# A change to a kernel

A Trainium2 kernel in Tile. Each change is traced through the code before it is run; then its result is given, and at the end why.

## The inputs

From the reference program:

~~~python
D_MODEL = 2048
BATCH = 1
SEQ = 1024
DEPTH = 1
MIX_WIDTH = D_MODEL
DA_HEADS = 8
DA_HEAD_DIM = 64
DA_WIDTH = DA_HEADS * 2 * DA_HEAD_DIM
GDN_HEADS = 8
GDN_HEAD_DIM = 128
GDN_WIDTH = GDN_HEADS * GDN_HEAD_DIM
CONV_K = 4
GDN_CHUNK = 64
Q_BLOCK = 128
REL_BUCKETS = 32
REL_MAX_DIST = 128
RMS_EPS = 1e-6
NEG_INF = -1e30
IN_COLS = 4 * DA_WIDTH + 4 * GDN_WIDTH + 2 * GDN_HEADS
kernel_name = "hymba_diffattn_gdn_hybrid"
_drawn_inputs = setup_inputs
def setup_inputs(seed: int = 0) -> dict:
    key = jax.random.key(seed)
    ks = jax.random.split(key, 16)
    f32 = jnp.float32
    x = jax.random.normal(ks[0], (BATCH, SEQ, D_MODEL), f32)
    norm_w = 1.0 + 0.02 * jax.random.normal(ks[1], (DEPTH, D_MODEL), f32)
    w_in = jax.random.normal(ks[2], (DEPTH, D_MODEL, IN_COLS), f32) * (D_MODEL ** -0.5)
    w_out = jax.random.normal(ks[3], (DEPTH, MIX_WIDTH, D_MODEL), f32) * (MIX_WIDTH ** -0.5)
    lambda_q1 = 0.1 * jax.random.normal(ks[4], (DEPTH, DA_HEAD_DIM), f32)
    lambda_k1 = 0.1 * jax.random.normal(ks[5], (DEPTH, DA_HEAD_DIM), f32)
    lambda_q2 = 0.1 * jax.random.normal(ks[6], (DEPTH, DA_HEAD_DIM), f32)
    lambda_k2 = 0.1 * jax.random.normal(ks[7], (DEPTH, DA_HEAD_DIM), f32)
    da_subln_w = 1.0 + 0.02 * jax.random.normal(ks[8], (DEPTH, 2 * DA_HEAD_DIM), f32)
    rel_bias = 0.5 * jax.random.normal(ks[9], (REL_BUCKETS, DA_HEADS), f32)
    conv_w = jax.random.normal(ks[10], (DEPTH, CONV_K, 3 * GDN_WIDTH), f32) * (CONV_K ** -0.5)
    a_log = jnp.log(jax.random.uniform(ks[11], (DEPTH, GDN_HEADS), f32, 1.0, 16.0))
    dt_bias = 0.1 * jax.random.normal(ks[12], (DEPTH, GDN_HEADS), f32)
    gdn_norm_w = 1.0 + 0.02 * jax.random.normal(ks[13], (DEPTH, GDN_HEAD_DIM), f32)
    final_norm_w = 1.0 + 0.02 * jax.random.normal(ks[14], (D_MODEL,), f32)
    return {"x": x, "norm_w": norm_w, "w_in": w_in, "w_out": w_out,
            "lambda_q1": lambda_q1, "lambda_k1": lambda_k1, "lambda_q2": lambda_q2, "lambda_k2": lambda_k2,
            "da_subln_w": da_subln_w, "rel_bias": rel_bias, "conv_w": conv_w, "a_log": a_log,
            "dt_bias": dt_bias, "gdn_norm_w": gdn_norm_w, "final_norm_w": final_norm_w}
def setup_inputs(seed=0):
    import zlib
    import numpy as np
    out = dict(_drawn_inputs(seed))
    spreads = {}
    factors = {'norm_w': 3.085,
     'lambda_k1': 5.876,
     'lambda_q2': 6.25,
     'da_subln_w': 8.0,
     'dt_bias': 8.0,
     'gdn_norm_w': 8.0,
     'final_norm_w': 2.785}
    for name, (base, spread) in spreads.items():
        noise = np.random.default_rng([zlib.crc32(name.encode()), seed]).standard_normal(out[name].shape)
        drawn = base * np.exp(spread * noise) if base else spread * noise
        out[name] = __import__('jax').numpy.asarray(drawn.astype(out[name].dtype))
    for name, factor in factors.items():
        out[name] = (out[name] * factor).astype(out[name].dtype)
    return out
~~~

## The kernel

This version passes the check below. Parts that the changes do not touch are left out, as marked.

~~~python
import math
from contextlib import ExitStack
import numpy as np
import concourse.bass as bass
import concourse.tile as tile
from concourse import mybir
from concourse.masks import make_identity
from concourse._compat import with_exitstack
F32 = mybir.dt.float32
F32R = mybir.dt.float32r
F16 = mybir.dt.float16
BF16 = mybir.dt.bfloat16
# ... lines 13 to 19 left out
D = 2048
H = 8
P = 128
NT = T // P
ND = D // P
NH = ND // 2
# ... lines 26 to 50 left out
blocked = set()
def parts_of(name, block):
    if name not in blocked:
        return [name]
    if isinstance(block, int):
        block = block,
    return [f"{name}@{i}" for i in (range(4) if block is None else block)]
class Op:
    def __init__(self, eng, name, fn, args, kw):
        block = kw.pop("block", None)
# ... lines 61 to 64 left out
        self.ins = [k for v in self.aps for k in parts_of(v.name, block)]
        self.psum = {v.name for v in self.aps if v.space == PSUM}
        self.outs = parts_of(self.out.name, block)
        if isinstance(kw.get("accum_out"), bass.AP):
            self.outs.append(kw["accum_out"].name)
    def cost(self):
# ... lines 71 to 81 left out
        if self.eng == "dve":
            if self.name == "tensor_reduce":
                n = free_len(kw["in_"])
            if self.name in ("tensor_copy", "tensor_scalar", "memset") and all(i.space != PSUM for i in self.aps):
# ... lines 86 to 98 left out
class Choice:
    def __init__(self, *ops, lean=0.0):
        self.ops, self.lean = ops, lean
# ... lines 102 to 111 left out
class Copy:
# ... lines 113 to 116 left out
class Lane:
    def __init__(self, name):
        self.name, self.tasks, self.head = name, [], None
    def push(self, task):
        self.tasks.append(task)
    def advance(self):
        moved = False
        while self.tasks:
            if self.head is not None:
# ... lines 126 to 134 left out
class Planner:
    def __init__(self, tc, lanes):
        self.tc, self.nc = tc, tc.nc
        self.free = dict(pe=0.0, act=0.0, dve=0.0, pool=0.0, queue=0.0, dma=0.0)
        self.wr, self.rd, self.base, self.after = {}, {}, {}, {}
        self.pending, self.nw, self.nr = [], {}, {}
        self.lanes = [Lane(n) for n in lanes]
        self.gone = 0.0
# ... lines 143 to 149 left out
    def touch(self, name):
        name = name.partition("@")[0]
        if name in self.after:
            prev, base = self.after[name]
            if prev is not None:
# ... lines 155 to 164 left out
            del self.after[name]
# ... lines 166 to 175 left out
    def ready(self, op):
        return max(self.free[op.eng], self.due(op))
    def due(self, op):
        t = 0.0
        if op.eng in SELF:
            name, lo, hi, end = self.recent.get(op.eng, ("", 0, 0, 0.0))
            for v in op.aps:
                if v.name == name:
                    a, b = span(v)
                    if a <= hi and lo <= b:
# ... lines 186 to 198 left out
    def pick(self, op):
# ... lines 200 to 202 left out
        for o in op.ops:
            t = self.ready(o)
            end = t + o.cost() + (op.lean if o is op.ops[0] else 0.0)
            if best is None or end < best[2]:
                best = o, t, end
        return best[:2]
    def do(self, op):
# ... lines 210 to 212 left out
        if LOG is not None:
            LOG.append((op.eng, op.name, t0, t1, op.line, t0 - self.free[op.eng], op.ins, op.outs))
        self.free[op.eng] = t1
# ... lines 216 to 222 left out
    def dma(self, out, in_):
        self.pending.append(Copy(out, in_))
        self.nw[out.name] = self.nw.get(out.name, 0) + 1
        self.nr[in_.name] = self.nr.get(in_.name, 0) + 1
    def dma_ready(self, d):
# ... lines 228 to 230 left out
        return max(self.free["queue"], self.ring[0], self.freed(o, "dma"), self.seen(self.wr.get(i, {}), "dma"),
                   self.seen(self.wr.get(o, {}), "dma"), self.seen(self.rd.get(o, {}), "dma"))
    def start(self, d):
# ... lines 234 to 240 left out
        self.free["queue"] = t0 + q
        size = free_len(d.out) * d.out.shape[0] * 4
        t1 = max(t0 + q + 0.65, self.free["dma"]) + max(size / 360e3, 0.05)
        if LOG is not None:
            LOG.append(("dma", o, t0, t1, 0, i, (), ()))
        self.free["dma"] = t1
# ... lines 247 to 251 left out
    def run(self, stop):
        while True:
            while any([lane.advance() for lane in self.lanes]):
# ... lines 255 to 258 left out
            for k, d in enumerate(self.pending):
# ... lines 260 to 267 left out
            busy = 0.0 if busy > self.free["pe"] + margin else self.free["pe"] + 0.2
            for lane in self.lanes:
                if isinstance(lane.head, (Op, Choice)):
# ... lines 271 to 275 left out
            if best is None:
                raise RuntimeError("every lane waits: " + str([(n.name, n.head) for n in self.lanes]))
            self.now = max(self.now, at)
            if isinstance(best, Copy):
# ... lines 280 to 283 left out
class Pool:
    def __init__(self, plan, stack, base=None, **kw):
# ... lines 286 to 288 left out
        self.base = plan.gone if base is None else base
        stack.callback(self.close)
    def tile(self, shape, dt, name, bufs=1):
        h = self.hist.setdefault(name, [])
        t = self.pool.tile(shape, dt, name=name, bufs=bufs)
        self.plan.after[t.name] = (h[-bufs] if len(h) >= bufs else None, {"": self.base})
        h.append(t.name)
        return t
    def close(self):
        plan = self.plan
        for h in self.hist.values():
            for k in h:
                while plan.nw.get(k) or plan.nr.get(k):
                    plan.start(next(d for d in plan.pending if k in (d.out.name, d.in_.name)))
                plan.gone = max(plan.gone, plan.last(k))
ORDER = (("A11", "B11"), ("S2", "T2"), ("S3", "T3"), ("S1", "T1"), ("A12", "B21"), ("A22", "T4"), ("S4", "B22"))
ENGINES = ("PE", "Activation", "DVE", "Pool", "SP")
@with_exitstack
def hybrid_trunk(ctx: ExitStack, tc: tile.TileContext, a, out):
    nc = tc.nc
    plan = Planner(tc, ("drain", "follow", "outputs", "weights", "tails", "keys", "lead", "products"))
    drain, follow, outputs, weights_, tails, keys, lead, main = plan.lanes
    pe, act, dve, pool = plan.engines
    dma = plan.dma
    cst = Pool(plan, ctx, name="cst", bufs=1)
    dram = Pool(plan, ctx, name="dram", bufs=1, space=DRAM)
    def scratch(name, shape):
        return dram.tile(shape, F32, name)
    def small(name, shape, dt=F32):
        return cst.tile(shape, dt, name)
    ident = small("ident", [P, P])
    make_identity(nc, ident)
    ones = small("ones", [P, P])
    mhalf = small("mhalf", [P, NT])
    for t, v in ((ones, 1.0), (mhalf, -0.5)):
        plan.do(pool.memset(t, v))
    gdn_w = small("gdn_w", [P, 1])
    sub_w = small("sub_w", [P, 1])
    w_in, w_out = a["w_in"][0], a["w_out"][0]
    x = a["x"][0]
    w_v = w_in.rearrange("(a p) c -> p a c", p=P)
    kd = [scratch(f"kd{h}", [P, T]) for h in range(H)]
    ed = [scratch(f"ed{h}", [P, NT, P]) for h in range(H)]
    u12d = [scratch(f"u12d{h}", [64, NT, 64]) for h in range(H)]
    khd = [scratch(f"khd{h}", [P, NT, P]) for h in range(H)]
    n12d = [scratch(f"n12d{h}", [64, NT, 64]) for h in range(H)]
    ad = scratch("ad", [H, NT, 2, 64, 64])
    ud = scratch("ud", [H, NT, 2, 64, 64])
    td = scratch("td", [H, NT, 2, 64, 64])
    grow = scratch("grow", [H * NT, P])
    mixed = [scratch(f"mixed{i}", [P, H, T]) for i in range(2)]
    qd = [scratch(f"qd{h}", [P, 3, T]) for h in range(H)]
    kdh = [scratch(f"kdh{h}", [P, T]) for h in range(H)]
    kdl = [scratch(f"kdl{h}", [P, T]) for h in range(H)]
    vdh = [scratch(f"vdh{h}", [P, NT, P]) for h in range(H)]
    vdl = [scratch(f"vdl{h}", [P, NT, P]) for h in range(H)]
    gd = [scratch(f"gd{h}", [P, T]) for h in range(H)]
    zd = [scratch(f"zd{h}", [P, T]) for h in range(H)]
    bvec = [scratch(f"bvec{h}", [P, VPITCH]) for h in range(H)]
    done = set()
    box = {}
    def when(*keys):
        return lambda: all(k in done for k in keys)
    def junk(n):
        return cst.tile([P, D // 2], BF16, "jkw")[:, :n]
    def silu2(y, th):
        yield act.activation(th, y, AF.Tanh, scale=0.5)
        yield dve.scalar_tensor_tensor(out=y, in0=th, scalar=1.0, in1=y, op0=ALU.add, op1=ALU.mult)
    def split(hi, lo, src, lean=None):
        yield act.activation(hi, src, AF.Copy)
        ops = [e.tensor_tensor(out=lo, in0=src, in1=f32(hi), op=ALU.subtract) for e in (dve, pool)]
        yield ops[0] if lean is None else Choice(*ops, lean=lean)
    right = ctx.enter_context(ExitStack())
    ph1 = ctx.enter_context(ExitStack())
    def rpool(stack, name):
        return Pool(plan, stack, name=name, bufs=1, side="right", reuse_waits="tile")
    hp = Pool(plan, ph1, name="hp", bufs=1)
    wp = Pool(plan, ph1, name="wp", bufs=1)
    hb = {n: (hp.tile([P, NH, 512], F16, f"{n}h"), hp.tile([P, NH, 512], F16, f"{n}l"))
          for n in ("B11", "T2", "T3", "T1", "B21", "T4", "B22")}
    blocked.clear()
    blocked.update(t.name for pair in hb.values() for t in pair)
    ps = Pool(plan, ctx, name="ps", bufs=1, space=PSUM)
    BANKS = 4
    def bank():
        return ps.tile([P, 512], F32, "bank", BANKS)
    def wide():
        return ps.tile([P, 512], F32, "prod", 2)
    side_free = [True]
    def side_bank():
        yield lambda: side_free[0]
        side_free[0] = False
        return ps.tile([P, 512], F32, "side")
    def side_done():
        side_free[0] = True
    def pow2_floor(dst, src):
        yield pool.tensor_tensor(out=dst, in0=src, in1=mhalf[:, :free_len(dst)], op=ALU.pow)
        yield dve.tensor_scalar(out=dst.bitcast(I32), in0=dst.bitcast(I32), scalar1=0x7F800000, scalar2=None,
                                op0=ALU.bitwise_and)
# ... lines 388 to 394 stand in the diff
        half_d = [slice(k * (D // 2), (k + 1) * (D // 2)) for k in range(2)]
        def load(m):
            if m >= 4:
# ... lines 398 to 411 stand in the diff
        yield dve.tensor_reduce(out=nmx[:, 0:1], in_=nw16, axis=AX.X, op=ALU.max)
        yield dve.tensor_reduce(out=nmx[:, 1:2], in_=nw16, axis=AX.X, op=ALU.min, negate=True)
        yield dve.tensor_tensor(out=nmx[:, 0:1], in0=nmx[:, 0:1], in1=nmx[:, 1:2], op=ALU.max)
        pt = wide()
        yield pe.transpose(out=pt[:1, :P], in_=nmx[:, 0:1], identity=ident)
        big = xs.tile([1, 1], F32, "big")
        yield dve.tensor_reduce(out=big, in_=pt[:1, :P], axis=AX.X, op=ALU.max)
        yield dve.tensor_scalar(out=big, in0=big, scalar1=1e-18, scalar2=2.0 ** -7, op0=ALU.max, op1=ALU.mult)
        yield dve.tensor_tensor(out=big, in0=big, in1=big, op=ALU.mult)
        yield pe.matmul(pt[:, :1], ones[:1], big, start=True, stop=True)
        hsq = xs.tile([P, 1], F32, "hsq")
        yield dve.tensor_copy(hsq, pt[:, :1])
        hsc = xs.tile([P, 1], F32, "hsc")
        yield from pow2_floor(hsc, hsq)
        yield dve.reciprocal(hun, hsc)
# ... lines 427 to 432 stand in the diff
                    yield act.activation(junk(D // 2), xt[tb][:, sl], AF.Square, accum_out=ss[:, k:k + 1])
                ms = xs.tile([P, 1], F32, "ms", 2)
                yield dve.tensor_tensor(out=ms, in0=ss[:, 0:1], in1=ss[:, 1:2], op=ALU.add)
                yield dve.tensor_scalar(out=ms, in0=ms, scalar1=1.0 / D, scalar2=EPS, op0=ALU.mult, op1=ALU.add)
                r = rs[tb] = xs.tile([P, 1], F32, "rs", 4)
                yield pool.tensor_tensor(out=r, in0=ms, in1=mhalf[:, 0:1], op=ALU.pow)
                yield pool.tensor_tensor(out=r, in0=r, in1=hsc, op=ALU.mult)
            for k, sl in enumerate(half_d):
                for tb in pair:
# ... lines 442 to 551 stand in the diff
        yield from pow2_floor(abs_, f2)
        yield act.activation(abst[:, :, :16], abw, AF.Copy, scale=abs_)
        yield dve.scalar_tensor_tensor(out=abst[:, :, 16:], in0=abw, scalar=abs_, in1=abst[:, :, :16],
# ... lines 555 to 561 stand in the diff
            yield when(("cols", i))
            cs = slice(i * P, (i + 1) * P)
            for m, (n, g, r) in enumerate(NARROW):
                bh, bl = hb[n]
                c0 = (r * 4 + i) * 32
                for k in range(NH):
                    yield pe.matmul(pt[:, c0:c0 + 32], bh[:, k, cs], abst[:, g * NH + k], start=m < 3 and k == 0,
                                    stop=False, block=i)
                    yield pe.matmul(pt[:, c0:c0 + 16], bl[:, k, cs], abst[:, g * NH + k, :16], start=False,
                                    stop=m != 2 and k == NH - 1, block=i)
        done.add("narrow")
# ... lines 573 to 582 stand in the diff
    issued, drained = [0], [0]
    W_LEAN = 0.5
    def weights():
        cur = None
        for j in range(len(jobs) + 1):
            nxt = {"j": j} if j < len(jobs) else None
            cols = jobs[j][0] if nxt is not None else None
            def load(n):
                c, g = {"A11": (0, 0), "A12": (0, 1), "A21": (1, 0), "A22": (1, 1)}[n]
                t = nxt[n] = wp.tile([P, NH, P], F32, "raw", 6)
                dma(t, w_v[:, g * NH:(g + 1) * NH, cols[c]:cols[c] + P])
            def square(n, k):
                return act.activation(junk(D // 2).rearrange("p (a c) -> p a c", a=NH), nxt[n], AF.Square,
                                      accum_out=nxt["ssq"][:, k:k + 1])
            def scaled(n, c):
                return act.activation(nxt[n], nxt[n], AF.Copy, scale=nxt["s"][:, c:c + 1])
            def wsplit(st, idx):
                g = 7 * st["j"] + idx
                yield lambda: issued[0] >= g - 2
                n = ORDER[idx][0]
                hi = wp.tile([P, NH, P], F16, "whi", 3)
                lo = wp.tile([P, NH, P], F16, "wlo", 3)
                yield act.activation(hi, st[n], AF.Copy)
                yield Choice(*(e.tensor_tensor(out=lo, in0=st[n], in1=hi, op=ALU.subtract) for e in (dve, pool)),
                             lean=1.0)
                ready_w[g] = hi, lo
            def either(**kw):
                ops = [e.tensor_tensor(**kw) for e in (dve, pool)]
                return Choice(*ops, lean=W_LEAN) if nxt["j"] == 0 else ops[1]
            if j == 0:
                yield when("loads")
            for i in range(7):
                if cur is not None and i < 5:
                    yield from wsplit(cur, i + 2)
                if nxt is None:
                    continue
                if i == 0:
                    nxt["ssq"] = wp.tile([P, 4], F32, "ssq", 2)
                    load("A11")
                elif i == 1:
                    load("A21")
                    yield square("A11", 0)
                elif i == 2:
                    nxt["S1"] = wp.tile([P, NH, P], F32, "raw", 6)
                    load("A12")
                    yield square("A21", 2)
                elif i == 3:
                    load("A22")
                    yield square("A12", 1)
                elif i == 4:
                    yield square("A22", 3)
                elif i == 5:
                    pt = yield from side_bank()
                    yield pe.matmul(pt[:, :4], ones, nxt["ssq"], start=True, stop=True)
                    f2 = wp.tile([P, 2], F32, "f2", 2)
                    yield dve.tensor_reduce(out=f2, in_=pt[:, :4].rearrange("p (b k) -> p b k", b=2), axis=AX.X,
                                            op=ALU.add)
                    side_done()
                    yield dve.tensor_scalar(out=f2, in0=f2, scalar1=2.0 ** -28, scalar2=1e-37, op0=ALU.mult,
                                            op1=ALU.max)
                    s = wp.tile([P, 2], F32, "sc", 2)
                    yield from pow2_floor(s, f2)
                    un = wp.tile([P, 4], F32, "un", 2)
                    yield dve.reciprocal(un[:, 0:2], s)
                    yield dve.scalar_tensor_tensor(out=un[:, 2:3], in0=s[:, 0:1], scalar=jobs[j][3], in1=un[:, 1:2],
                                                   op0=ALU.mult, op1=ALU.mult)
                    yield dve.tensor_tensor(out=un[:, 3:4], in0=un[:, 0:1], in1=hun, op=ALU.mult)
                    nxt["s"], nxt["u"], nxt["back"] = s, un[:, 3:4], un[:, 2:3]
                    state[j] = nxt
                    yield scaled("A11", 0)
                    yield scaled("A21", 1)
                    yield from wsplit(nxt, 0)
                    yield scaled("A22", 1)
                    yield either(out=nxt["S1"], in0=nxt["A21"], in1=nxt["A22"], op=ALU.add)
                    s2 = nxt["S2"] = wp.tile([P, NH, P], F32, "raw", 6)
                    yield either(out=s2, in0=nxt["S1"], in1=nxt["A11"], op=ALU.subtract)
                    nxt["S3"] = nxt["A21"]
                    yield either(out=nxt["S3"], in0=nxt["A11"], in1=nxt["A21"], op=ALU.subtract)
                    yield scaled("A12", 0)
                else:
                    yield from wsplit(nxt, 1)
                    nxt["S4"] = nxt["S2"]
                    yield either(out=nxt["S4"], in0=nxt["A12"], in1=nxt["S2"], op=ALU.subtract)
# ... lines 666 to 668 left out
    def ev_tile(name):
        flags = users.get(name, [])
        yield lambda: all(flags)
        users[name] = []
        return box["kp" if name == "U1" else "ev"].tile([P, 512 + HALO], F32, name)
    def consume(name, task):
# ... lines 675 to 680 left out
        outputs.push(run())
    def early():
        tiles = [wide(), wide()]
        for i in range(4):
            yield when(("cols", i))
            cs = slice(i * P, (i + 1) * P)
            for g, pt in enumerate(tiles):
                yield lambda: g in ready_w
                w, b = ready_w[g], hb[ORDER[g][1]]
                for k in range(NH):
                    yield pe.matmul(pt[:, cs], w[0][:, k], b[0][:, k, cs], start=k == 0, stop=False, block=i)
                    yield pe.matmul(pt[:, cs], w[0][:, k], b[1][:, k, cs], start=False, stop=False, block=i)
                    yield pe.matmul(pt[:, cs], w[1][:, k], b[0][:, k, cs], start=False, stop=k == NH - 1, block=i)
                if i == 3:
                    issued[0] += 1
                    drain.push(collect(0, g, pt))
    def products():
        yield from early()
        for j in range(len(jobs)):
            for idx in range(7):
# ... lines 701 to 704 left out
                w, b = ready_w.pop(g), hb[ORDER[idx][1]]
# ... lines 706 to 711 left out
                drain.push(collect(j, idx, pt))
    acc_ = {}
    def collect(j, idx, pt):
# ... lines 715 to 719 left out
        def add(dst, other):
            return dve.scalar_tensor_tensor(out=dst[:, HALO:], in0=pt, scalar=u, in1=other[:, HALO:], op0=ALU.mult,
                                            op1=ALU.add)
        def rescale(t):
            return act.activation(t[:, HALO:], t[:, HALO:], AF.Copy, scale=back)
        def halo(dst, src):
            yield pool.memset(src[:, :HALO], 0.0)
            yield pool.tensor_copy(dst[:, 1:HALO], src[:, 512 + 1:])
        if idx == 0:
            q = acc_["q"] = yield from ev_tile("q")
            yield act.activation(q[:, HALO:], pt, AF.Copy, scale=u)
# ... lines 731 to 761 left out
        elif idx == 5:
# ... lines 763 to 786 left out
    def aux(dt=F32):
        return box["ev"].tile([P, 512], dt, "c0")
    def decay():
        with ExitStack() as st:
# ... lines 791 to 803 left out
            pt = bank()
            yield pe.transpose(out=pt[:, :96], in_=cw, identity=ident[:96, :96])
            yield dve.tensor_copy(cwT, pt[:, :96])
            yield when("narrow")
# ... lines 808 to 830 left out
            pt = bank()
# ... lines 832 to 834 left out
            pt = bank()
# ... lines 836 to 838 left out
            pt = bank()
            yield pe.transpose(out=pt[:64, :P], in_=Gf, identity=ident)
# ... lines 841 to 846 left out
            yield dve.tensor_tensor(out=wj, in0=gl, in1=Gc, op=ALU.subtract)
# ... lines 848 to 850 left out
        tails.push(tables())
    def conv_silu(X, ct, y):
        def w(j):
            return cwT[:, j * 24 + ct:j * 24 + ct + 1]
        yield act.activation(y, X[:, HALO:], AF.Copy, scale=w(3))
# ... lines 856 to 860 left out
    def key_conv(h, hf, X):
        yield lambda: "kp" in box and (h in ytile or h < 3 or ("key", h - 3) in done)
# ... lines 863 to 867 left out
        if len(halves) == 2:
            keys.push(key_head(h, y))
            if h == H - 2:
                keys.push(inverse())
    def key_head(h, y):
# ... lines 873 to 886 left out
        for g in range(2):
            pt = bank()
            for k in range(4):
                c = 4 * g + k
                yield pe.transpose(out=pt[:, k * P:(k + 1) * P], in_=y[:, c * P:(c + 1) * P], identity=ident)
# ... lines 892 to 895 left out
        yield dve.tensor_scalar(out=sk, in0=sk, scalar1=4.0 * EPS, scalar2=None, op0=ALU.add)
        yield pool.tensor_tensor(out=rk[:, h], in0=sk, in1=mhalf[:, :NT], op=ALU.pow)
        for c in range(NT):
            yield dve.scalar_tensor_tensor(out=e[:, c], in0=e[:, c], scalar=Gc[:, h, c:c + 1], in1=low,
                                           op0=ALU.subtract, op1=ALU.add)
        pts = []
        for g in range(2):
            pt = bank()
# ... lines 904 to 906 left out
            pts.append(pt)
        yield act.activation(e, e, AF.Exp)
        dma(ed[h], e)
        yield dve.tensor_tensor(out=wj[:, h], in0=wj[:, h], in1=rk[:, h], op=ALU.mult)
        yield dve.tensor_tensor(out=brk[:, h], in0=beta[:, h], in1=rk[:, h], op=ALU.mult)
        yield dve.scalar_tensor_tensor(out=nd, in0=brk[:, h], scalar=-1.0, in1=rk[:, h], op0=ALU.mult, op1=ALU.mult)
        for c in range(NT):
            yield dve.scalar_tensor_tensor(out=n[:, c], in0=pts[c // 4][:, c % 4 * P:(c % 4 + 1) * P],
                                           scalar=nd[:, c:c + 1], in1=e[:, c], op0=ALU.mult, op1=ALU.mult)
        yield dve.scalar_tensor_tensor(out=rki[:, h], in0=sk, scalar=0.5, in1=rk[:, h], op0=ALU.mult, op1=ALU.mult)
        yield pool.tensor_tensor(out=kt, in0=kt, in1=wj[:, h].unsqueeze(2).to_broadcast([P, NT, P]), op=ALU.mult)
        dma(khd[h], kt)
        done.add(("key", h))
# ... lines 920 to 922 left out
    def inverse():
        yield when("tables")
# ... lines 925 to 932 left out
        keys.push(operands("a"))
# ... lines 934 to 953 left out
    def merge(mg):
        def load(h):
            n12 = mg.tile([64, NT, 64], F32, "n12", 2)
            dma(n12, n12d[h])
            t11 = mg.tile([64, NT, 64], F32, "t11", 2)
            dma(t11, td[h, :, 0].rearrange("c j i -> j c i"))
            u22 = mg.tile([64, NT, 64], F32, "u22", 3)
            dma(u22, ud[h, :, 1].rearrange("c j i -> j c i"))
            return n12, t11, u22
        def step(lhs, rhs):
            pt = bank()
# ... lines 965 to 967 left out
        def keep(pt):
            yt = mg.tile([64, NT, 64], F32, "yt", 3)
            yield act.activation(yt, pt[:64].rearrange("p (c i) -> p c i", c=NT), AF.Copy)
            return yt
        nxt = {0: load(0), 1: load(1)}
        pt = yield from step(*nxt[0][:2])
        for h in range(H):
            yt = yield from keep(pt)
            if h + 2 < H:
                nxt[h + 2] = load(h + 2)
# ... lines 978 to 982 left out
    def tables():
        with ExitStack() as st:
# ... lines 985 to 992 left out
            for i, nme in enumerate(("lambda_q1", "lambda_k1", "lambda_q2", "lambda_k2")):
# ... lines 994 to 1001 left out
            yield dve.tensor_tensor(out=nlam, in0=lam[:, 1:2], in1=lam[:, 0:1], op=ALU.subtract)
            yield dve.tensor_scalar(out=nlam, in0=nlam, scalar1=LAMBDA_INIT, scalar2=None, op0=ALU.subtract)
            yield dve.tensor_scalar(out=sub_s, in0=sub_w, scalar1=0.5 * (1.0 - LAMBDA_INIT) * P ** 0.5, scalar2=None, op0=ALU.mult)
            for h in range(H):
                pb = bank()
# ... lines 1007 to 1010 left out
        done.add("tables")
    def hsl(hf):
        return slice(hf * 512, hf * 512 + 512)
    def gate_half(d, hf, X):
# ... lines 1015 to 1017 left out
        done.add((d.name, hf))
    def qk_half(h, key, hf, X):
        y = X[:, HALO:]
        hi = aux(F32R)
        yield from split(hi, y.bitcast(F32R), y, 1.0)
        if key:
            places = (kdh[h], f32(hi)), (kdl[h], y)
        else:
            places = (qd[h][:, 0], f32(hi)), (qd[h][:, 1], y), (qd[h][:, 2], f32(hi))
        for d, t in places:
            dma(d[:, hsl(hf)], t)
        if not key and hf:
            done.add(("qk", h))
    def v_half(h, hf, X):
        v = X[:, HALO:]
        pt = yield from side_bank()
        for k in range(4):
            yield pe.transpose(out=pt[:, k * P:(k + 1) * P], in_=v[:, k * P:(k + 1) * P], identity=ident)
        hi = aux(F32R)
        yield from split(hi, v.bitcast(F32R), pt)
        side_done()
        for d, t in ((vdh, f32(hi)), (vdl, v)):
            dma(d[h][:, 4 * hf:4 * hf + 4], t.rearrange("p (k v) -> p k v", k=4))
    LEAD = 4
    probs, freed = [0], set()
    def attention():
        tp = box["tp"]
        first = issued[0]
        plan.margin = lambda: 1.2 if (at[0] - LEAD) * (start_gdn - first) > len(units) * (issued[0] - first) else 0.3
# ... lines 1047 to 1049 left out
        tiles, sums, prob = {}, {}, {}
# ... lines 1051 to 1054 left out
        def kload(h, m):
            if h >= H or ("qk", h) not in done or (h, m) in kst:
# ... lines 1057 to 1061 left out
        def qload(i):
            if i >= len(units) or i in qst or ("qk", units[i][0]) not in done:
# ... lines 1064 to 1071 left out
        def scores(i):
# ... lines 1073 to 1081 left out
            for lo_, hi_ in spans(qb):
                s = bank()
# ... lines 1084 to 1090 left out
        def fill():
            while at[0] < len(units):
                u = units[at[0]]
                n = len(spans(u[1]))
                if live[0] + n > BANKS or ("qk", u[0]) not in done:
# ... lines 1096 to 1100 left out
        def peaks(u):
            h, qb, m = u
            n = (qb + 1) * P
            nm = mins[u] = tp.tile([P, 2], F32, "nm", 2)
            if h not in bias:
                bload(h)
            for k, (s, lo_, hi_) in enumerate(tiles[u]):
# ... lines 1108 to 1113 left out
                yield dve.tensor_reduce(out=nm[:, k:k + 1], in_=s[:, :w], axis=AX.X, op=ALU.max, negate=True)
            if len(tiles[u]) > 1:
                yield dve.tensor_tensor(out=nm[:, 0:1], in0=nm[:, 0:1], in1=nm[:, 1:2], op=ALU.min)
            if qb == NT - 1 and m and h + 1 < H:
                bload(h + 1)
        def powers(u):
# ... lines 1120 to 1127 left out
            if m == 0:
                sums[h, qb] = tp.tile([P, 2, 2], F32, "sum", 2)
            l = sums[h, qb][:, m]
            for k, (s, lo_, hi_) in enumerate(tiles[u]):
# ... lines 1132 to 1136 left out
        def mixture(u):
            h, qb, m = u
            l = sums[h, qb]
# ... lines 1140 to 1148 left out
            for k, (s, lo_, hi_) in enumerate(tiles[u]):
# ... lines 1150 to 1153 left out
            if qb % 2:
                follow.push(attend(h, qb // 2, (prob[h, qb - 1], prob[h, qb]), l1[h]))
        for i, u in enumerate(units):
            if at[0] <= i:
                yield when(("qk", u[0]))
# ... lines 1159 to 1174 left out
    def attend(h, pr, pm, l1):
# ... lines 1176 to 1179 left out
        def turn(g):
            pt = yield from side_bank()
            lay = [(2 * g, 0, 256), (2 * g + 1, 0, 256)] if g < pr else [(2 * g, 0, 256), (2 * g + 1, 128, 128)]
            off, spots = 0, []
            for kb, q0, w in lay:
                spots.append((kb, q0, w, off))
                for qq in range(q0 // P, 2):
                    yield pe.transpose(out=pt[:, off:off + P], in_=pm[qq][kb // 4][0][:, kb % 4 * P:(kb % 4 + 1) * P],
                                       identity=ident)
                    off += P
            if g % 2 or g == pr:
                freed.update(p[g // 2][1] for p in pm)
            ah = tp.tile([P, 512], F32R, "ah", 2)
            al = tp.tile([P, 512], F32R, "al", 2)
            yield from split(ah[:, :off], al[:, :off], pt[:, :off])
            side_done()
            return ah, al, spots
        nxt = yield from turn(0)
        n = 4 * h + pr
        yield lambda: n == 0 or ("attend", (n - 1) // 4, (n - 1) % 4) in done
        po = ps.tile([P, 512], F32, "av")
        for g in range(pr + 1):
            (ah, al, spots), nxt = nxt, (yield from turn(g + 1)) if g < pr else None
            for kb, q0, w, o0 in spots:
                first, last = kb == 0, kb == 2 * pr + 1
                dst = po[:, q0:q0 + w]
                yield pe.matmul(dst, vh[:, kb], ah[:, o0:o0 + w], start=first, stop=False)
                yield pe.matmul(dst, vl[:, kb], ah[:, o0:o0 + w], start=False, stop=False)
                yield pe.matmul(dst, vh[:, kb], al[:, o0:o0 + w], start=False, stop=last)
        tails.push(conclude(h, pr, po, l1))
        if pr == 3 and h + 1 < H:
            load_values(h + 1)
    def conclude(h, pr, po, l1):
# ... lines 1213 to 1217 left out
        yield act.activation(oT, po[:, :256], AF.Copy)
        ss = tp.tile([P, 2], F32, "ss", 2)
        for qq in range(2):
            yield pe.transpose(out=po[:, 256 + qq * P:256 + (qq + 1) * P], in_=oT[:, qq * P:(qq + 1) * P],
                               identity=ident)
        for qq in range(2):
            yield act.activation(junk(P), po[:, 256 + qq * P:256 + (qq + 1) * P], AF.Square, accum_out=ss[:, qq:qq + 1])
        yield dve.scalar_tensor_tensor(out=ss, in0=l1[:, 2 * pr:2 * pr + 2], scalar=P * EPS, in1=ss, op0=ALU.mult,
                                       op1=ALU.add)
        yield pool.tensor_tensor(out=ss, in0=ss, in1=mhalf[:, :2], op=ALU.pow)
        for qq in range(2):
            yield act.activation(oT[:, qq * P:(qq + 1) * P], po[:, 256 + qq * P:256 + (qq + 1) * P], AF.Copy,
                                 scale=ss[:, qq:qq + 1])
        for qq in range(2):
            yield pe.transpose(out=po[:, qq * P:(qq + 1) * P], in_=oT[:, qq * P:(qq + 1) * P], identity=ident)
        yield dve.scalar_tensor_tensor(out=gt, in0=po[:, :256], scalar=sub_s, in1=gt, op0=ALU.mult, op1=ALU.mult)
        dma(mixed[0][:, h, tp2], gt)
        done.add(("attend", h, pr))
    heads = {}
    def head_state(h):
        if "gp" not in box:
            yield when(("attend", H - 1, 3))
# ... lines 1240 to 1243 left out
        if h not in heads:
            if h >= 2:
                yield when(("scan", h - 2))
            gp = box["gp"]
            heads[h] = dict(qT=gp.tile([P, T], F32, "qT", 2), vr=gp.tile([P, NT, P], F32, "vr", 2),
                            rq=gp.tile([P, NT], F32, "rq", 2), parts=0)
        return heads[h]
    def gdn_part(st, h):
        st["parts"] += 1
        if st["parts"] == 4:
            follow.push(scan(h))
    def query_half(h, hf, X):
# ... lines 1256 to 1258 left out
        pt = yield from side_bank()
        for k in range(4):
            yield pe.transpose(out=pt[:, k * P:(k + 1) * P], in_=qh[:, k * P:(k + 1) * P], identity=ident)
# ... lines 1262 to 1266 left out
    def value_half(h, hf, X):
# ... lines 1268 to 1270 left out
        pt = yield from side_bank()
        for k in range(4):
            yield pe.transpose(out=pt[:, k * P:(k + 1) * P], in_=y[:, k * P:(k + 1) * P], identity=ident)
        for k in range(4):
            c = 4 * hf + k
            yield act.activation(st["vr"][:, c], pt[:, k * P:(k + 1) * P], AF.Copy, scale=rki[:, h, c:c + 1])
# ... lines 1277 to 1294 left out
    def scan(h):
# ... lines 1296 to 1300 left out
        yield dve.tensor_scalar(out=rq, in0=rq, scalar1=4.0 * EPS, scalar2=None, op0=ALU.add)
        yield pool.tensor_tensor(out=rq, in0=rq, in1=mhalf[:, :NT], op=ALU.pow)
        yield dve.tensor_scalar(out=rq, in0=rq, scalar1=P ** -0.5, scalar2=None, op0=ALU.mult)
        def scores(g):
            kT, qk = ahead[h, g][:2]
            pt = bank()
# ... lines 1307 to 1318 left out
        for c in range(NT):
            kT, qk, U, kh = ahead[h, c // 4]
            k = c % 4
            tb, tk = slice(c * P, (c + 1) * P), slice(k * P, (k + 1) * P)
            R = vr[:, c]
            if c:
                pt = bank()
# ... lines 1326 to 1329 left out
                p1 = bank()
                yield pe.matmul(p1[:, :P], qT[:, tb], S, start=True, stop=True)
            p2 = bank()
            yield pe.matmul(p2[:, :P], U[:, k], R, start=True, stop=True)
            vn = gp.tile([P, P], F32, "vn", 2)
            yield act.activation(vn, p2[:, :P], AF.Copy, scale=brk[:, h, c:c + 1])
            if c:
                yield act.activation(o[:, c], p1[:, :P], AF.Copy, scale=eg[:, h, c:c + 1])
            p4 = bank()
# ... lines 1339 to 1347 left out
            p3 = bank()
# ... lines 1349 to 1358 left out
        tails.push(scan_end(h, so))
    def scan_end(h, so):
# ... lines 1361 to 1363 left out
        for g in range(2):
            yield when((zd[h].name, g))
            dma(zts[g], zd[h][:, hsl(g)])
        sc = gp.tile([P, NT], F32, "sc", 2)
        yield dve.tensor_tensor(out=sc, in0=rq, in1=rq, op=ALU.mult)
        yield dve.scalar_tensor_tensor(out=sc, in0=sc, scalar=1.0 / P, in1=so, op0=ALU.mult, op1=ALU.mult)
        yield dve.tensor_scalar(out=sc, in0=sc, scalar1=EPS, scalar2=None, op0=ALU.add)
        yield pool.tensor_tensor(out=sc, in0=sc, in1=mhalf[:, :NT], op=ALU.pow)
        yield dve.scalar_tensor_tensor(out=sc, in0=sc, scalar=0.5, in1=rq, op0=ALU.mult, op1=ALU.mult)
        for g in range(2):
# ... lines 1374 to 1376 left out
            pt = bank()
            for k in range(4):
                yield pe.transpose(out=pt[:, k * P:(k + 1) * P], in_=o[:, 4 * g + k], identity=ident)
# ... lines 1380 to 1382 left out
        done.add(("scan", h))
    LATE_Z, Z_AFTER = 2, {7: 6}
    def job(c0, c1, conv, sink, second=1.0):
        jobs.append(((c0, c1), conv, sink, second))
# ... lines 1387 to 1406 left out
    outputs.push(startup())
    weights_.push(weights())
    main.push(products())
    add, sub = ALU.add, ALU.subtract
# ... lines 1411 to 1435 left out
    def prepare(r, side, blocks, names):
        hi, lo = (hp.tile([P, 4, 512], F32R, n) for n in names)
        blocked.update((hi.name, lo.name))
        w = 1 if len(blocks) > 1 else 2
        for c in range(0, 4, w):
            ks = slice(c, c + w)
            kw = dict(block=tuple(range(c, c + w)))
            src = raw[r, side, blocks[0]][:, ks]
            if w == 1:
                x2 = raw[r, side, blocks[1]][:, c]
                t = spare[side][c % len(spare[side])]
                yield Choice(*(e.tensor_tensor(out=t, in0=src[:, 0], in1=x2, op=blocks[2]) for e in (dve, pool)),
                             lean=SUM_LEAN)
                src = t.unsqueeze(1)
            yield act.activation(hi[:, ks], src, AF.Copy, **kw)
            yield Choice(*(e.tensor_tensor(out=lo[:, ks], in0=src, in1=f32(hi[:, ks]), op=sub, **kw)
                           for e in (dve, pool)), lean=LO_LEAN)
        return hi, lo
    SUM_LEAN, LO_LEAN = 0.0, 1.0
    def acc_load(pool_, tag, bufs, pr, tb, parts):
        w = 1024 // len(parts)
        for part in parts:
            t = pool_.tile([P, w], F32, tag, bufs)
            c0 = pr * 1024 + part * w
            dma(t, x[tb * P:(tb + 1) * P, c0:c0 + w])
            for j in range(w // 512):
                acc[tb, 2 * pr + part + j] = t[:, j * 512:(j + 1) * 512]
            whole.setdefault(tb, []).append((t, c0))
    whole = {}
    def gdn_done():
        return all(("scan", h) in done for h in range(H)) and drained[0] == LAST and not outputs.tasks
    def second_half():
# ... lines 1468 to 1470 left out
        for tb in (4, 5, 6, 7, 0, 1, 2, 3):
            acc_load(fp, "acc", 8, 1, tb, (0,))
        for side in "ab":
            spare[side].append(fp.tile([P, 512], F32, f"spare_{side}"))
    def operands(side):
        left = side == "a"
        lead_in = ("21", "11", "22", "12") if left else ("12", "11", "22", "21")
        for n, name in enumerate(lead_in[:3]):
            yield lambda: issued[0] >= LAST - (6, 5, 4)[n if n == 2 else 0 if left else 1]
            block_load(0, side, name)
            if n == 1 and not left:
                for tb in (4, 5, 6, 7, 0, 1):
                    acc_load(wp, "raw", 6, 0, tb, (0,))
# ... lines 1484 to 1510 left out
    def out_products():
        for g in range(7 * len(ROUNDS)):
            r, m = divmod(g, 7)
            pr = ROUNDS[r][1]
            for tl in range(4):
# ... lines 1516 to 1521 left out
                for q, (lt, rt) in enumerate(((ah, bh), (al, bh), (ah, bl))):
                    for k in range(4):
                        yield pe.matmul(pt, lt[:, k, t0], rt[:, k], start=q + k == 0, stop=q == 2 and k == 3, block=k)
                drain.push(collect_out(pt, tl, pr, PRODS[m][2]))
# ... lines 1526 to 1530 left out
            if r == 3 and m in (4, 6):
                for tl in range(4):
                    outputs.push(last_norm(tl + (4 if m == 4 else 0)))
# ... lines 1534 to 1540 left out
    def last_norm(tb):
        yield lambda: count[2] >= ends[tb] and "fnw" in box
        fp = box["fp"]
        tiles = whole[tb]
        ss = fp.tile([P, 4], F32, "fss", 2)
        for k, (t, c0) in enumerate(tiles):
            yield act.activation(junk(free_len(t)), t, AF.Square, accum_out=ss[:, k:k + 1])
        ms = fp.tile([P, 1], F32, "fms", 2)
        yield dve.tensor_reduce(out=ms, in_=ss[:, :len(tiles)], axis=AX.X, op=ALU.add)
        yield dve.tensor_scalar(out=ms, in0=ms, scalar1=1.0 / D, scalar2=EPS, op0=ALU.mult, op1=ALU.add)
        rs = fp.tile([P, 1], F32, "frs", 2)
        yield pool.tensor_tensor(out=rs, in0=ms, in1=mhalf[:, 0:1], op=ALU.pow)
        for t, c0 in tiles:
            n = free_len(t)
            yield dve.scalar_tensor_tensor(out=t, in0=t, scalar=rs, in1=box["fnw"][:, c0:c0 + n], op0=ALU.mult,
                                           op1=ALU.mult)
            dma(out[tb * P:(tb + 1) * P, c0:c0 + n], t)
    weights_.push(operands("b"))
    main.push(out_products())
    plan.run(lambda: not any(n.tasks for n in plan.lanes))
    while plan.pending:
        plan.start(plan.pending[0])
    if LOG is not None:
# ... lines 1564 to 1595 left out
~~~

## The check

Each version is built for the chip and then run in the instruction-level simulator with its race detector on. The run must end, and the outputs must be finite and agree with the reference within bounds. A version can fail by a data race, a semaphore race, a deadlock, NaN or inf, wrong values, a read of memory that it has not written, or a refusal by the build. The simulator fills memory that was never written with NaN and refuses most reads of bytes that still belong to an earlier tile. Tile gives a tile its slot at its first write; tiles of one tag take their slots in the order in which the code first writes them, while other ready work may be reordered; a deadlock over slots is found when the kernel is built. The race detector takes semaphore waits and drains, with what follows from them, as order. Queue order serves between TensorE's matmuls and transposes, except in the row-tile case below; on another engine it does not order a compute instruction's write after an earlier compute instruction's read, whatever the distance. It also counts as data races, when nothing orders them, two engines on one PSUM bank and 32-partition quadrant, reads included; two matmuls from different row tiles of one tiling mode into one bank and quadrant; and two Pool instructions in which different Q7 cores both read or both write the same 16 partitions, the cores being counted from each operand's start partition. A wait on an engine's compute instruction covers its earlier compute instructions. Most reads of SBUF or PSUM bytes last written under another tensor's name are refused, padding included.

## Change 1, to the kernel above

~~~diff
--- before.py
+++ after.py
@@ -388,7 +388,7 @@
     hun = small("hun", [P, 1])
     SEQ = (4, 0, 5, 1, 6, 2, 7, 3)
     xt = {}
-    def normalise(xs):
+    def normalise(xs, abw):
         nwb = xs.tile([P, D], F32, "nwb")
         nw16 = xs.tile([P, ND], F32, "nw16")
         dma(nw16, a["norm_w"][0].rearrange("(p a) -> p a", p=P))
@@ -398,14 +398,19 @@
                 yield when(("turned", m - 4))
             t = xt[SEQ[m]] = xs.tile([P, D], F32, "xt", 4)
             dma(t, x[SEQ[m] * P:(SEQ[m] + 1) * P, :])
+            done.add(("loaded", m))
+        def rest():
+            for m in range(4, 8):
+                yield from load(m)
         for m in range(2):
             yield from load(m)
         for sl in half_d:
             dma(nwb[:, sl], bcast_rows(a["norm_w"][0, sl]))
-        done.add("narrow_in")
+        dma(abw, w_v[:, :, 8192:8208])
         for m in range(2, 4):
             yield from load(m)
         done.add("loads")
+        follow.push(rest())
         dma(gdn_w, a["gdn_norm_w"].rearrange("o p -> p o"))
         dma(sub_w, a["da_subln_w"].rearrange("o p -> p o"))
         nmx = xs.tile([P, 2], F32, "nmx")
@@ -427,6 +432,7 @@
         for i in range(4):
             pair = SEQ[2 * i:2 * i + 2]
             rs = {}
+            yield when(("loaded", 2 * i + 1))
             for tb in pair:
                 ss = xs.tile([P, 2], F32, "ss", 2)
                 for k, sl in enumerate(half_d):
@@ -442,110 +448,93 @@
                     yield dve.scalar_tensor_tensor(out=xt[tb][:, sl], in0=xt[tb][:, sl], scalar=rs[tb], in1=nwb[:, sl],
                                                    op0=ALU.mult, op1=ALU.mult)
                     done.add(("normed", tb, k))
-            if i < 2:
-                for m in range(2 * i + 4, 2 * i + 6):
-                    yield from load(m)
     def combine(xs):
         turns = [(n, nm) for n in range(8) for nm in ("B12", "B11", "B22", "B21")]
-        turned, gone = [0], [0]
-        pts = {}
-        def turn(wait):
-            while turned[0] < len(turns) and turned[0] < gone[0] + 5:
-                n, nm = turns[turned[0]]
+        turned, gone = [0], set()
+        pts, b12, sb = {}, {}, {}
+        def turn():
+            for m, (n, nm) in enumerate(turns):
                 i, q = n // 2, n % 2
+                far = nm in ("B22", "B21")
                 tb = i + 4 * (nm in ("B12", "B22"))
-                d0 = 4 * q + (8 if nm in ("B22", "B21") else 0)
-                key = "normed", tb, int(nm in ("B22", "B21"))
-                if key not in done:
-                    if not wait:
-                        return
-                    yield when(key)
-                if turned[0] % 5 < 4:
-                    pt = bank()
-                elif wait or side_free[0]:
-                    pt = yield from side_bank()
-                else:
-                    return
+                yield lambda: all(k in gone for k in range(m - 4))
+                yield when(("normed", tb, int(far)))
+                pt = bank() if m % 5 < 4 else (yield from side_bank())
+                for k in range(4):
+                    c0 = (4 * q + 8 * far + k) * P
+                    yield pe.transpose(out=pt[:, k * P:(k + 1) * P], in_=xt[tb][:, c0:c0 + P], identity=ident)
                 pts[nm, n] = pt
-                for k in range(4):
-                    c0 = (d0 + k) * P
-                    yield pe.transpose(out=pt[:, k * P:(k + 1) * P], in_=xt[tb][:, c0:c0 + P], identity=ident)
-                turned[0] += 1
-                if q and nm in ("B22", "B21"):
+                if q and far:
                     done.add(("turned", 2 * i + (nm == "B21")))
-                if wait:
-                    return
-        def need(m, n):
-            while (m, n) not in pts:
-                yield from turn(True)
-        def free():
-            if gone[0] % 5 == 4:
+        def free(nm, n):
+            m = turns.index((n, nm))
+            if m % 5 == 4:
                 side_done()
-            gone[0] += 1
-            yield from turn(False)
-        b12 = {}
+            gone.add(m)
+        def need(nm, n):
+            return lambda: (nm, n) in pts
         def first(n):
-            yield from need("B12", n)
+            yield need("B12", n)
             b12[n] = xs.tile([P, 512], F32, "b12", 2)
             yield act.activation(b12[n], pts["B12", n], AF.Copy)
-            yield from free()
-        def parts(n):
+            free("B12", n)
+        def make(n, m, l, r):
+            if n:
+                yield when(("split", m, n - 1))
+            elif m == "T4":
+                yield when("abst")
+            t = sb[m, n] = xs.tile([P, 512], F32, m)
+            yield dve.tensor_tensor(out=t, in0=l, in1=r, op=ALU.subtract)
+            done.add((m, n))
+        def sums():
+            yield from first(0)
+            for n in range(8):
+                yield need("B11", n)
+                yield from make(n, "T1", b12[n], pts["B11", n])
+                yield need("B22", n)
+                yield from make(n, "T3", pts["B22", n], b12[n])
+                yield from make(n, "T2", pts["B22", n], sb["T1", n])
+                yield need("B21", n)
+                yield from make(n, "T4", pts["B21", n], sb["T2", n])
+                if n + 1 < 8:
+                    yield from first(n + 1)
+        def parts(m, n):
             i, q = n // 2, n % 2
-            sb = {m: xs.tile([P, 512], F32, m) for m in ("T1", "T2", "T3", "T4")}
-            dst = {m: [t[:, 4 * q:4 * q + 4, i * P:(i + 1) * P] for t in hb[m]] for m in hb}
-            def src(m):
-                return (sb[m] if m in sb else pts[m, n]).rearrange("p (k t) -> p k t", k=4)
-            def hi(m):
-                ops = [e.activation(dst[m][0], src(m), AF.Copy, block=i) if e is act else
-                       e.tensor_copy(dst[m][0], src(m), block=i) for e in (dve, act)]
-                return Choice(*ops, lean=0.4) if m in sb else ops[1]
-            def lo(m):
-                ops = [e.tensor_tensor(out=dst[m][1], in0=src(m), in1=dst[m][0], op=ALU.subtract, block=i)
-                       for e in (dve, pool)]
-                return Choice(*ops, lean=1.5) if m in sb else ops[0]
-            yield from need("B11", n)
-            yield dve.tensor_tensor(out=sb["T1"], in0=b12[n], in1=pts["B11", n], op=ALU.subtract)
-            yield from need("B22", n)
-            yield dve.tensor_tensor(out=sb["T3"], in0=pts["B22", n], in1=b12[n], op=ALU.subtract)
-            yield dve.tensor_tensor(out=sb["T2"], in0=pts["B22", n], in1=sb["T1"], op=ALU.subtract)
-            yield hi("B11")
-            yield hi("T1")
-            yield lo("T1")
-            yield lo("B11")
-            yield from free()
-            yield hi("B22")
-            yield hi("T3")
-            yield lo("T3")
-            yield from need("B21", n)
-            yield when("abst")
-            yield dve.tensor_tensor(out=sb["T4"], in0=pts["B21", n], in1=sb["T2"], op=ALU.subtract)
-            yield lo("B22")
-            yield from free()
-            yield hi("B21")
-            yield hi("T2")
-            yield lo("T2")
-            yield lo("B21")
-            yield from free()
-            if n + 1 < 8:
-                yield from first(n + 1)
-            yield hi("T4")
-            yield lo("T4")
-            if q:
-                done.add(("cols", i))
-        yield from first(0)
-        for n in range(8):
-            yield from parts(n)
+            hi, lo = (t[:, 4 * q:4 * q + 4, i * P:(i + 1) * P] for t in hb[m])
+            src = (sb if m in SUMS else pts)[m, n].rearrange("p (k t) -> p k t", k=4)
+            ops = dve.tensor_copy(hi, src, block=i), act.activation(hi, src, AF.Copy, block=i)
+            yield Choice(*ops, lean=0.4) if m in SUMS else ops[1]
+            ops = [e.tensor_tensor(out=lo, in0=src, in1=hi, op=ALU.subtract, block=i) for e in (dve, pool)]
+            yield Choice(*ops, lean=1.5) if m in SUMS else ops[0]
+            done.add(("split", m, n))
+        SUMS = "T1", "T3", "T2", "T4"
+        def split_sums():
+            for n in range(8):
+                for m in SUMS:
+                    yield when((m, n))
+                    yield from parts(m, n)
+        def split_blocks():
+            for n in range(8):
+                for m, after in (("B11", "T1"), ("B22", "T2"), ("B21", "T4")):
+                    yield when((after, n))
+                    yield from parts(m, n)
+                    free(m, n)
+                yield when(("split", "T4", n))
+                if n % 2:
+                    done.add(("cols", n // 2))
+        keys.push(turn())
+        drain.push(split_blocks())
+        tails.push(split_sums())
+        yield from sums()
     NARROW = (("B11", 0, 0), ("B21", 1, 1), ("T1", 0, 2), ("B22", 1, 2))
     abu = small("abu", [P, 1])
-    def narrow(xs):
-        abw = xs.tile([P, 512], F32, "T4")[:, :256].rearrange("p (a c) -> p a c", a=ND)
+    def narrow(xs, abw):
+        yield when("loads")
         abst = xs.tile([P, ND, 32], F16, "abst")
         abq = xs.tile([P, 1], F32, "abq")
         f2 = xs.tile([P, 1], F32, "abf")
         abs_ = xs.tile([P, 1], F32, "abs")
         pt = box["ab"] = ps.tile([P, 512], F32, "av")
-        yield when("narrow_in")
-        dma(abw, w_v[:, :, 8192:8208])
         yield act.activation(junk(256).rearrange("p (a c) -> p a c", a=ND), abw, AF.Square, accum_out=abq)
         yield pe.matmul(pt[:, :1], ones, abq, start=True, stop=True)
         yield dve.tensor_scalar(out=f2, in0=pt[:, :1], scalar1=2.0 ** -28, scalar2=1e-37, op0=ALU.mult, op1=ALU.max)
@@ -555,7 +544,7 @@
                                        op0=ALU.mult, op1=ALU.subtract)
         done.add("abst")
         yield dve.reciprocal(abu, abs_)
-        keys.push(narrow_sums(abst))
+        follow.push(narrow_sums(abst))
     def narrow_sums(abst):
         pt = box["ab"]
         for i in range(4):
@@ -573,10 +562,11 @@
     def startup():
         with ExitStack() as st:
             xs = rpool(st, "xs")
-            follow.push(normalise(xs))
-            drain.push(narrow(xs))
+            abw = xs.tile([P, 512], F32, "T4")[:, :256].rearrange("p (a c) -> p a c", a=ND)
+            lead.push(normalise(xs, abw))
+            follow.push(narrow(xs, abw))
             yield from combine(xs)
-            yield when("narrow")
+            yield when("narrow", ("cols", 3))
         box["ev"] = rpool(right, "ev")
         lead.push(decay())
     ready_w, state = {}, {}
~~~

### Trace

1. The diff, hunk by hunk.
   - `normalise` takes `abw`. Each load adds `("loaded", m)`. Loads 4 to 7 move to a `rest()` task on `follow`. `dma(abw, ...)` is issued between loads 1 and 2.
   - The pair loop waits on `("loaded", 2 * i + 1)`, and the inline loads go.
   - `combine` becomes four tasks: `turn` on `keys`, `split_blocks` on `drain`, `split_sums` on `tails`, `sums` inside `outputs`. Tags: `bank` (4), `side`, `b12` (2), `T1` to `T4` (1 each).
   - `narrow` takes `abw` and waits on `loads`. `narrow_sums` moves to `follow`.
   - `startup` creates `abw` under tag `T4`, pushes `normalise` to `lead` and `narrow` to `follow`, and ends on `narrow` and `("cols", 3)`.

2. Does `rest` read or overwrite `xt` wrongly? Tag `xt` has 4 slots. Load 4 waits on `("turned", 0)`, set at n=1, B22, with i=0: tb = 0+4 = 4 = `SEQ[0]`. `("turned", 1)` comes with B21, tb = 0 = `SEQ[1]`. At i=1 they are tb 5 and 1, `SEQ[2]` and `SEQ[3]`. With q=1 and the far half, each is the last transpose group of that tile, and `done.add` follows the four yields. The last, load 7, waits on `("turned", 3)`. Each slot's readers are emitted before the new DMA.

3. Can `normalise` index an absent `xt`? Pair 0 waits on loaded 1, pair 1 on loaded 3, pair 2 on 5, pair 3 on 7. `done.add(("loaded", m))` follows the assignment, so even `m=6` is set before 7. This closes.

4. Who is ahead of whom on `follow`? `narrow` is first, `rest` is pushed after `done.add("loads")`, and `narrow_sums` only at the end of `narrow`. `narrow` needs `loads`, so `rest` is always queued ahead of `narrow_sums`. Does that cycle? `rest` needs turned 0 to 3, so `keys`, `outputs`, `drain` and `tails` must pass n=0..3. They need `abst` once (T4 at n=0), which `narrow` gives before `rest` runs. `narrow_sums` then waits on `cols`, which no later `follow` task feeds. No cycle.

5. PSUM slots in `turn`. m=0..3 take bank slots 0 to 3, m=4 takes `side`. m=5 takes the slot of m=0 and waits for k in range(1), that is 0 gone. m=8 takes the slot of m=3 and waits for 0..3. m=9 is `side` again, with 0..4 gone and `side_free`. Middle, m=19 is (4, B21) on `side` and waits for 0..14. Last, m=31 (7, B21) waits for 0..26 and reuses the bank of m=26. Every reuse is covered, and only `turn` creates `bank` tiles before `decay`.

6. Does the chain of `gone` close on itself? m=0 is freed by `first(0)`. (B11,0) waits on T1, B22 on T2, B21 on T4. T1 needs m=0 and m=1, T3 and T2 need m=2, T4 needs m=3 and `abst`. None waits for m of 5 or more. For n=1: m=5 needs 0 gone, m=6 needs 1, m=7 needs 2, all from n=0. `first(1)` frees m=4. At n=7 the same distances hold. No deadlock here.

7. The side bank is shared with `weights`. `turn` holds it from m=4 until `first(1)` calls `free`. `weights` holds it over one matmul and one reduce, whose inputs need nothing from `turn`. `side_free` gives exclusive use, and both holders let go without needing the other.

8. Single-slot `T1` to `T4`. `make(n, ...)` waits on `("split", m, n - 1)`, set after both the high and low halves. T1 is also read by the T2 subtraction and T2 by T4, both earlier in `sums` itself. `split_sums` takes T1, T3, T2, T4, the order in which `sums` makes them. `b12` has 2 slots, and `first(n+1)` follows the reads of `b12[n]`. Arguments such as `sb["T1", n]` are looked up after that entry is set.

9. The `T4` slot under `abw`. Its DMA is queued before `loads`, and `narrow` waits on `loads`, so no read precedes the write. The last `abw` read is the `scalar_tensor_tensor` before `done.add("abst")`. T4 at n=0 waits on `abst`, so the first T4 write follows. The DMA writes 16×16 = 256 floats per partition, exactly the view, and 8192:8208 ends at `IN_COLS` = 8208.

10. PSUM read by two engines? DVE reads B22 for T3 and T2, then ScalarE reads it for the high half in another task. `when((after, n))` fixes the emission order, and Tile serialises same-bank pairs of engines. DVE does the low half of a PSUM block: `ops[0]` is chosen, so Pool never touches PSUM. Pool and DVE low halves of sums read SBUF only. Shapes are [P,4,128] on both sides.

11. Is `cols` complete? `split_blocks` waits on `("split", "T4", n)`. T4 is last in `split_sums`, so T1, T3 and T2 are split too, and B11, B22, B21 were done just before. At odd n both q halves exist: n=1 gives cols 0, n=7 gives cols 3. All seven `hb` pairs but none more are covered: three blocks and four sums.

12. Does `xs` close early? `startup` waits on `narrow` and cols 3. All transposes are emitted, thus every `normed` scaling, which ends `normalise`. `rest` precedes `narrow_sums`, and `abs_` is last read before that push. `decay` goes on `lead` behind a finished task.

13. `hun` is read by `weights` at i=5, with only `loads` as a wait, and `normalise` moved from lane 2 to lane 7. Could the read be emitted first? `hun` needs `nw16`, the first DMA queued, and about a dozen tiny operations. `weights` needs four 512 KiB loads queued after at least four 1 MiB x tiles, then four squares and a `ones` matmul. `run` compares the lanes' modelled start times, so the `hun` chain is several microseconds ahead. The choice lines of `run` are partly left out. This rests on time, not on a flag, and stays a small doubt.

14. `wide()` in `normalise`: its tile is written during the `hun` chain, while `early` writes its two only after cols 0. `pt` is last read by the copy to `hsq`, long before. `narrow` holds `av` from its first matmul through `narrow_sums`, and groups per 32-column area still run in turn.

15. Forecast: no certain fault appears. The riskiest access is the T4 write over `abw`, closed by `yield when("abst")` in `make`. The bank reuse is closed by the `gone` test. The remaining doubt is the `hun` read of step 13, which the modelled times should keep in order. The version is expected to pass.

Verdict before the run: it passes the check (chance of passing: 82 in 100).

### Result

The version passed the check.

## Why change 1 passed

A near version read memory that it had not written, or went out of bounds:

~~~text
RuntimeError: Attempt to read data for psum tensor bank_294 (id: 5) accessed memory that's uninitialized
~~~

From that version to this one:

~~~diff
--- before.py
+++ after.py
@@ -460,8 +460,9 @@
                 yield lambda: all(k in gone for k in range(m - 4))
                 yield when(("normed", tb, int(far)))
-                pt = pts[nm, n] = bank() if m % 5 < 4 else (yield from side_bank())
+                pt = bank() if m % 5 < 4 else (yield from side_bank())
                 for k in range(4):
                     c0 = (4 * q + 8 * far + k) * P
                     yield pe.transpose(out=pt[:, k * P:(k + 1) * P], in_=xt[tb][:, c0:c0 + P], identity=ident)
+                pts[nm, n] = pt
                 if q and far:
                     done.add(("turned", 2 * i + (nm == "B21")))
~~~

Up to three lanes now share a transposed bank: `turn` writes it, `sums` reads it, and for every block but B12 `split_blocks` reads it too. A reader in `sums` is admitted only by `need`, which returns `lambda: (nm, n) in pts`. The key is therefore the flag for the data, and it must appear only after the four transposes are emitted. The line `pts[nm, n] = pt`, standing after the `for k in range(4)` loop, does this. `split_blocks` waits on `("T1", n)`, `("T2", n)` or `("T4", n)`, each set after a `make` that itself passed `need`.

The near version wrote `pt = pts[nm, n] = bank() ...` before the loop. Each `yield pe.transpose(...)` gives control back to the planner, so `sums` could emit `act.activation(b12[n], pts["B12", n], AF.Copy)` or a `make` subtraction on a bank whose transposes were not all emitted. Tile orders a read only after writes already emitted, so nothing held it. The message says a read of psum tensor `bank_294` met uninitialized memory; which reader it was is not named, likely a copy or subtraction in `sums`.

The deciding rule comes from the code: presence in `pts` is the only wait. The simulator's message shows the breach.

The other edge is closed by `all(k in gone for k in range(m - 4))` before reuse, and `free` runs after the reads.

On a chip. No chip run of this version is shown, and a pass in the simulator leaves that open.

The trace in hindsight. The forecast was right. Step 4 overstates one count: `("turned", 3)` comes with m=15, which waits only for groups 0 to 10 to be gone, so `outputs`, `drain` and `tails` need not pass n=3; its conclusion of no cycle stands. Steps 5, 6 and 8 hold: recounted, m=5, 8, 19 and 31 wait for 1, 4, 15 and 27 earlier groups to be gone, and m=31 does reuse the bank of m=26. The trace never asked when `pts[nm, n]` is set relative to the four transposes, although `need` tests nothing else; step 2 made that check only for the `turned` flag. Step 13 rested on modelled time and left-out lines of `run`; the pass settles, for this schedule, that the `hun` read came after its write. Its order on other schedules was not run.

To carry over. When one generator is split into lanes that hand tiles over through a dictionary, check that the key a reader waits on is set after the last yielded write of that tile, not when the tile is created.
